# A change to a kernel

A Trainium2 kernel in raw Bass. Each change is traced through the code before it is run; then its result is given, and at the end why.

## The inputs

From the reference program:

~~~python
D_MODEL = 1024
BATCH = 1
SEQ = 512
DEPTH = 1
ROPE_THETA = 10000.0
RMS_EPS = 1e-6
NEG_INF = -1e30
MLA_HEADS = 8
MLA_Q_RANK = 256
MLA_KV_RANK = 128
MLA_NOPE_DIM = 64
MLA_ROPE_DIM = 32
MLA_V_DIM = 64
MLA_QK_DIM = MLA_NOPE_DIM + MLA_ROPE_DIM
MLA_WIDTH = MLA_HEADS * MLA_V_DIM
Q_BLOCK = 128
DIL_CONFIGS = ((128, 1), (512, 4), (2048, 16))
DIL_GROUPS = len(DIL_CONFIGS)
DIL_HEADS_PER_GROUP = 8
DIL_HEAD_DIM = 64
DIL_HEADS = DIL_GROUPS * DIL_HEADS_PER_GROUP
DIL_QKV_WIDTH = DIL_HEADS * DIL_HEAD_DIM
DIL_WIDTH = DIL_HEADS_PER_GROUP * DIL_HEAD_DIM
IN_SPLITS = (MLA_Q_RANK, MLA_KV_RANK, MLA_ROPE_DIM, MLA_WIDTH,
             DIL_QKV_WIDTH, DIL_QKV_WIDTH, DIL_QKV_WIDTH, DIL_WIDTH,
             D_MODEL, D_MODEL)
IN_WIDTH = sum(IN_SPLITS)
GRID_W = 64
MEM_TOKENS = 256
MLSTM_HEADS = 4
MLSTM_QK_DIM = 64
MLSTM_V_DIM = 128
MLSTM_CHUNK = 64
MLSTM_CONV = 5
NA_HEADS = 8
NA_HEAD_DIM = 32
NA_WIN_ROWS = 8
NA_WIN_COLS = 16
MEM_HEADS = 4
MEM_HEAD_DIM = 64
def setup_inputs(seed=0):
    out = dict(first_inputs(seed))
    for name, value in second_inputs(seed + 1).items():
        if name != "x":
            out[name + "_2"] = value
    return out
def setup_inputs(seed=0):
    import zlib
    import numpy as np
    out = dict(_drawn_inputs(seed))
    spreads = {}
    factors = {'attn_norm_g': 8.0,
     'b_gate': 8.0,
     'mla_q_norm_g': 8.0,
     'mla_kv_norm_g': 8.0,
     'conv_b_2': 30.906,
     'b_igate_2': 64.0,
     'g_na_q_2': 6.801,
     'g_na_k_2': 7.307,
     'rpb_2': 28.524,
     'g_mem_2': 6.6,
     'g_mem_q_2': 8.0,
     'g_mem_k_2': 8.0,
     'g_mlstm_2': 7.412}
    for name, (base, spread) in spreads.items():
        noise = np.random.default_rng([zlib.crc32(name.encode()), seed]).standard_normal(out[name].shape)
        drawn = base * np.exp(spread * noise) if base else spread * noise
        out[name] = __import__('jax').numpy.asarray(drawn.astype(out[name].dtype))
    for name, factor in factors.items():
        out[name] = (out[name] * factor).astype(out[name].dtype)
    return out
~~~

## The kernel

This version passes the check below. Parts that the changes do not touch are left out, as marked.

~~~python
import numpy as np
import concourse.bass as bass
from concourse import mybir
F32 = mybir.dt.float32
F32R = mybir.dt.float32r
I32 = mybir.dt.int32
ALU = mybir.AluOpType
ACT = mybir.ActivationFunctionType
AX = mybir.AxisListType
NEG = -1e30
KB = 1024
P = 128
G_QN, G_KVN, G_BG, G_MIX, G_CW, G_CB, G_ML, G_FFN, G_MEM, G_NAQ, G_NAK, G_MQ, G_MK = (
# ... lines 14 to 46 left out
    def wait_ge(self, sem, value):
        if self.met.get(sem.name, 0) < value:
            self.met[sem.name] = value
            self.eng.wait_ge(sem, value)
# ... lines 51 to 54 left out
def merge(main, n_main, side, n_side, lead=0):
    done = k = 0
    while done < min(lead, n_main):
        done += 1
        next(main, None)
    for _ in side:
        k += 1
        while done < n_main * k // n_side:
            done += 1
            next(main, None)
    for _ in main:
        pass
# ... lines 67 to 72 stand in the diff
        self.running = []
    def step(self, m=None):
        new = [] if m is None else [self.chain(m)]
        for g in new + list(self.running):
            if next(g, True):
# ... lines 78 to 89 left out
def program(nc, a, out):
    sems = {}
    def S(name):
        if name not in sems:
            sems[name] = nc.alloc_semaphore(name)
        return sems[name]
# ... lines 96 to 112 left out
    HTH = fixed("HTH", [P, 8, 512], F32R)
    HTL = fixed("HTL", [P, 8, 512], F32R)
    IDENT = fixed("IDENT", [P, P])
# ... lines 116 to 125 left out
    TRIF = nc.alloc_sbuf_tensor_at("TRIF", [P, 512], F32, offset=shared)
    TRIB = nc.alloc_sbuf_tensor_at("TRIB", [P, 512], F32, offset=shared + 2048)
    VT = nc.alloc_sbuf_tensor_at("VT", [P, 7, 256], F32, offset=shared)
    arena = top[0]
    def at(name, kb, shape, dt=F32):
        off = arena + int(kb * KB)
        assert off % 32 == 0
        assert off + 4 * int(np.prod(shape[1:])) <= 229344, name
        return nc.alloc_sbuf_tensor_at(name, shape, dt, offset=off)
    PS = nc.alloc_psum_tensor("PS", [P, 8, 512], F32)
    D = [0, 1, 2, 3]
    A0, A1, AT, AO = 4, 5, 6, 7
# ... lines 138 to 151 left out
    ssn, SSB, HN, RD = sc(12), sc(16), sc(64), sc(16)
# ... lines 153 to 160 left out
    CTH = at("CTH", 65, [P, 3, 512], F32R)
    CTL = at("CTL", 71, [P, 3, 512], F32R)
# ... lines 163 to 189 left out
    maxima_dram = nc.dram_tensor("maxima_rows", [2, 4, 512], F32, kind="Internal").ap()
# ... lines 191 to 195 left out
    ATH = at("ATH", 24.5, [P, 4, 512], F32R)
    ATL = at("ATL", 32.5, [P, 4, 512], F32R)
    YA = at("YA", 89.5, [P, 8, 512])
    X1 = at("X1", 24.5, [P, 4, 1024])
    TS = [at("TS0", 0, [P, 4, 512]), at("TS1", 8, [P, 4, 512])]
    DTH = at("DTH", 73, [P, 4, 512], F32R)
    DTL = at("DTL", 81, [P, 4, 512], F32R)
    MH = at("MH", 40.5, [P, 8, 512], F32R)
    ML = at("ML", 57, [P, 8, 512], F32R)
    MT = at("MT", 0, [P, 2, 1024])
    MTH = at("MTH", 8, [P, 8, 256], F32R)
    MTL = at("MTL", 73, [P, 8, 256], F32R)
    H2 = at("H2", 89.5, [P, 4, 1024])
# ... lines 209 to 224 left out
    ACOL = at("ACOL", 61, [P, 4, 64])
    EMC = at("EMC", 62, [P, 4, 64])
    CI = at("CI", 0, [P, 4, 516])
    QK = at("QK", 8.125, [P, 4, 512])
    V1 = at("V1", 40.5, [P, 4, 516])
    OS = at("OS", 92.5, [P, 4, 512])
# ... lines 231 to 238 stand in the diff
    QMF = at("QMF", 8.125, [P, 2, 512])
    SBW = [at(f"SBW{i}", 8.125 + 2 * i + (0.125 if i > 1 else 0), [P, 512]) for i in range(4)]
    SB = [at(f"SB{i}", 8.125 + i + (0.125 if i > 3 else 0), [P, 256]) for i in range(8)]
# ... lines 242 to 244 left out
    Y = at("Y", 89, [P, 8, 512])
# ... lines 246 to 261 left out
    def gcol(i):
        return GT[:, i:i + 1]
# ... lines 264 to 275 left out
    UNITS, JOB = [], {}
    mm_n = [0]
    def job(key, W, c0, ncols, nk, kind, x, form="t", nb=4, banks=D, tiles=None, keep=None, pack=None, on_pool=False):
        K = W.shape[0] // P
        us = []
        for k0 in range(0, K, nk):
            us.append(len(UNITS))
            UNITS.append(dict(W=W, c0=c0, n=ncols, k0=k0, nk=min(nk, K - k0), pack=pack, pool=on_pool))
        tiles = nb if tiles is None else tiles
        JOB[key] = dict(us=us, nb=nb, banks=banks, kind=kind, x=x, form=form, keep=keep, K=K, mm=mm_n[0], tiles=tiles)
        mm_n[0] += tiles
    def extra_tiles(key, tiles):
        JOB[key] = dict(mm=mm_n[0], tiles=tiles)
        mm_n[0] += tiles
    w_in, w2 = a["w_in"][0], a["w_in_2"][0]
    HT, CTs, ATs, DTs = (HTH, HTL), (CTH, CTL), (ATH, ATL), (DTH, DTL)
# ... lines 292 to 295 left out
    for g in (1, 2, 0):
        for j, c in enumerate("qk"):
            job((c, g), w_in, 928 + 1536 * j + 512 * g, 512, 4, "rope", HT, "f", keep=0)
        if g == 2:
            job(("v", g), w_in, 928 + 3072 + 512 * g, 512, 4, "vturn", HT, "f", keep=0)
        else:
            job(("v", g), w_in, 928 + 3072 + 512 * g, 512, 4, "v", HT, "t" if g == 0 else "t4")
    job("zd", w_in, 5536, 512, 4, "z", HT)
    for n in range(2):
        job(("gm", n), w_in, 6048 + 512 * n, 512, 4, "sig", HT, "f")
    for n in range(2):
        job(("om", n), a["w_o_mla"][0], 512 * n, 512, 4, "times", ATs, "f")
# ... lines 308 to 322 stand in the diff
    projs = [a["w_proj_mlstm_2"][0], a["w_proj_na_2"][0], a["w_proj_mem_2"][0]]
    for n in range(2):
        job(("gt", 0, n), w2, 2576 + 512 * n, 512, 4, "sig", HT, "f")
    for n in range(2):
        job(("pj", 0, n), projs[0], 512 * n, 512, 4, "times", (HMH, HML), "f")
    for n in range(2):
        for j in (1, 2):
            job(("gt", j, n), w2, 2576 + 1024 * j + 512 * n, 512, 4, "sig", HT, "f")
# ... lines 331 to 344 left out
        for key, J in JOB.items():
# ... lines 346 to 362 left out
    for key, J in JOB.items():
# ... lines 364 to 386 left out
    def packed(u, dst):
# ... lines 388 to 390 left out
        if UNITS[u]["pack"] == "uq":
            turned = cols(768, 1024)
# ... lines 393 to 395 left out
    def dense_walk(key, later):
        J = JOB[key]
        for n, u in enumerate(J["us"]):
# ... lines 399 to 401 left out
            for m in range(J["nb"]):
# ... lines 403 to 406 left out
                for k in range(nk):
                    if k:
                        if k == min(2, nk - 1):
                            while len(later) > (later[0][3] if later and nk >= 4 else nk < 4):
                                _, of, i, _ = later.pop(0)
# ... lines 412 to 423 left out
        for _, of, i, _ in later:
# ... lines 425 to 432 left out
    def turned(name, f):
        return S("turned"), TURN[name] + f + 1
    SPLIT, n_split = {}, 0
    for name, n in (("x", 8), ("ct", 3), ("at", 4), ("dt", 4), ("mt", 8), ("h2", 8), ("hm", 4), ("nt", 2), ("em", 2),
                    ("h3", 8)):
        SPLIT[name] = n_split
# ... lines 439 to 441 left out
    def turned_lo(name, f):
        return S("turned_lo"), SPLIT[name] + f + 1
# ... lines 444 to 518 left out
    def tensor_engine():
        held = {b: [] for b in range(8)}
        later = []
        def open_bank(b):
            for sem, value in held[b]:
                pe.wait_ge(sem, value)
# ... lines 525 to 608 left out
        def turn(src, nf, nt, banks, ready, reader, n0=0, of=IDENT):
            for f in range(nf):
                b = banks[f % len(banks)]
                open_bank(b)
                for sem, value in ready:
                    pe.wait_ge(sem, value)
                for t in range(nt):
                    ins = tensor.transpose(PS[:, b, t * P:(t + 1) * P], src(f, t), of[:, :])
                ins.then_inc(S("turned"), 1)
                held[b] = [(S(reader), n0 + f + 1)]
# ... lines 619 to 666 left out
        tensor.transpose(PS[:, 4, 0:8], GA[0:8, :], IDENT[0:8, 0:8]).then_inc(S("turned"), 1)
        held[4] = [(S("gta"), 1)]
# ... lines 669 to 671 left out
        tensor.transpose(PS[:, 5, 0:G_ROWS], GS[0:G_ROWS, :], IDENT[0:G_ROWS, 0:G_ROWS]).then_inc(S("turned"), 1)
        held[5] = [(S("gt"), 1)]
# ... lines 674 to 676 left out
        pe.wait_ge(*turned_lo("ct", 2))
# ... lines 678 to 739 left out
        merge(first_half(), 128, attend(("dil", 0), [(S("roped"), 24), (S("vv"), 12)]), 96, 4)
        drive(dense(("gd", 0)))
        drive(dense(("gd", 1)))
        turn(lambda f, t: OM[:, t, f * P:(f + 1) * P], 4, 4, [4, 5, 6, 7], [(S("gdil"), 4)], "turned_lo", SPLIT["dt"])
        drive(dense(("od", 0)))
# ... lines 745 to 752 stand in the diff
        open_bank(5)
        for kk in range(8):
            pe.wait_ge(*turned_lo("h2", kk))
            ins = mm3(bank(5), WIFH[:, kk, :], WIFL[:, kk, :], HTH[:, kk, :], HTL[:, kk, :], kk == 0, kk == 7)
        ins.then_inc(S("mm"), 1)
        held[5] = [(S("ri"), 1)]
        def gate_rows():
            for _ in range(4):
                yield
            pe.wait_ge(S("bm"), 1)
            open_bank(7)
            for t in range(4):
                tensor.transpose(PS[:, 7, 64 * t:64 * t + 64], RA[0:64, t * P:(t + 1) * P], IDENT[0:64, 0:64])
                ins = tensor.transpose(PS[:, 7, 256 + 64 * t:320 + 64 * t], RF[0:64, t * P:(t + 1) * P],
                                       IDENT[0:64, 0:64])
# ... lines 768 to 781 stand in the diff
            pe.wait_ge(S("v1"), 4)
            pe.wait_ge(S("emc"), 1)
            pe.wait_ge(S("masks_in"), 64)
            n_o = 0
            for h in range(4):
                r = slice(64 * (h % 2), 64 * (h % 2) + 64)
                for i in (0, 2):
                    open_bank(A0)
                    open_bank(A1)
                    for j, b in ((i, A0), (i + 1, A1)):
                        tensor.matmul(bank(b), QK[r, 2 + h // 2, j * P:(j + 1) * P], QK[r, h // 2, :], start=True,
                                      stop=True).then_inc(S("ms"), 1)
                        held[b] = [(S("tw"), 8 * h + 2 * j + 2)]
                    yield
                    yield
                for d in range(2):
                    for t0 in (0, 2):
                        b = (AO, AT)[n_o % 2]
                        n_o += 1
                        open_bank(b)
                        for t in (t0, t0 + 1):
                            ii = list(range(0, t + 1)) if d == 0 else list(range(t, 4))
                            for i in ii:
                                pe.wait_ge(S("tw"), 8 * h + 2 * i + d + 1)
                                ins = tensor.matmul(PS[:, b, 129 * (t - t0):129 * (t - t0) + 129],
                                                    WT[:, 4 * d + i, t * P:(t + 1) * P],
                                                    V1[:, i, 129 * h:129 * h + 129], start=i == ii[0], stop=i == ii[-1])
# ... lines 809 to 815 stand in the diff
        for j in range(4):
            b = (6, 7)[j % 2]
            open_bank(b)
# ... lines 819 to 824 left out
            ins.then_inc(S("turned"), 1)
# ... lines 826 to 857 left out
        for r in range(2):
# ... lines 859 to 861 left out
            us = JOB["dn", r]["us"]
# ... lines 863 to 881 left out
    def scalar_engine():
        later = []
        steps = [0] * len(UNITS)
        def split_step(u):
            U, q = UNITS[u], steps[u]
            steps[u] = 5 if U["pack"] else q + 1
            if U["pack"] or q < 4:
                act.wait_ge(*raw_in(u))
                if u >= NHL:
                    act.wait_ge(S(USED[u - NHL][0]), USED[u - NHL][1])
            if U["pack"]:
                for src, dst in packed(u, weight_views(u)[0]):
                    scalar.activation(dst, src, ACT.Copy).then_inc(S("hi"), 1)
            elif q < 4:
                c = quarter(u, q)
                scalar.activation(WH[u % NHL][:, c], RAW[u % NRAW][:, c], ACT.Copy).then_inc(S("hi"), 1)
# ... lines 898 to 900 left out
        def split_out(dst, src, name, f, g=1.0):
            act.wait_ge(*turned(name, f))
            scalar.activation(dst, src, ACT.Copy, scale=g).then_inc(S("turned_hi"), 1)
        def rope_rows(key, m, rows):
            e, b = ROPE[key] + m, JOB[key]["banks"][m]
            scale = 0.125 if key[0] == "q" else 1.0
            for q in rows:
                src = q ^ 1
                ins = scalar.activation(T1[32 * q:32 * q + 32, e % 2, :], PS[32 * src:32 * src + 32, b, :], ACT.Copy,
                                        scale=scale)
            return ins
        def tile(key, m):
# ... lines 913 to 915 left out
            if kind == "cq":
                act.wait_ge(S("xn"), 4)
                scalar.activation(CT[:, m, :], PS[:, b, 0:416], ACT.Copy).then_inc(S("ct"), 1)
# ... lines 919 to 926 left out
            elif kind == "v":
                if key[1] == 0:
                    act.wait_ge(S("attended"), BASE["dil", 2])
                scalar.activation(QKV[key[1]][2][:, m, :], bank(b), ACT.Copy).then_inc(S("vv"), 1)
            elif kind == "vturn":
                act.wait_ge(S("mq_dve"), 8)
                scalar.activation(permuted(T3[:, m % 2, :], 2), natural(bank(b), 2), ACT.Copy).then_inc(S("vx"), 1)
            elif kind == "sig":
                if key[0] == "gm":
# ... lines 936 to 938 left out
                    dst, bias = YA[:, 4 * key[1] + m, :], gcol(G_BG + 4 * key[1] + m)
                elif key[0] == "gd":
# ... lines 941 to 943 left out
                    dst, bias = TS[key[1]][:, m, :], gcol(G_BG + 8 + 4 * key[1] + m)
                elif key[1] == 0:
                    act.wait_ge(S("hg"), 4)
                    dst, bias = Y[:, 4 * key[2] + m, :], 0.0
                else:
# ... lines 949 to 953 left out
                    dst, bias = TSb[key[1] - 1][:, m, :], 0.0
                scalar.activation(dst, bank(b), ACT.Sigmoid, bias=bias).then_inc(S("sig"), 1)
            elif kind == "res" and key[0] == "out":
                n, c = key[1], slice(512 * key[1], 512 * key[1] + 512)
                i = RES[key] + m
                for x, ready, src in ((0, "res", X1), (1, "xf", H2)):
# ... lines 960 to 962 left out
                    scalar.activation(JUNK[x][:, :], src[:, m, c], ACT.Square,
                                      accum_out=SSB[:, 4 * m + 2 * n + x:4 * m + 2 * n + x + 1]).then_inc(S("sq"), 1)
            elif kind == "res":
                n, c = key[1], slice(512 * key[1], 512 * key[1] + 512)
                act.wait_ge(S("res"), RES[key] + m + 1)
                scalar.activation(H3[:, m, c], X1[:, m, c], ACT.Square,
                                  accum_out=ss3[:, 2 * m + n:2 * m + n + 1]).then_inc(S("sq_ffn"), 1)
            elif kind == "kvm":
                scalar.activation(KM[:, m, :], PS[:, b, 0:256], ACT.Copy)
                scalar.activation(VM[:, m, :], PS[:, b, 256:512], ACT.Copy).then_inc(S("km"), 1)
            elif kind == "conv":
                scalar.activation(CI[:, m, 2:514], bank(b), ACT.Copy).then_inc(S("ci"), 1)
            elif kind == "v1":
                act.wait_ge(S("edges"), 3)
                scalar.activation(V1[:, m, :].rearrange("p (h c) -> p h c", h=4)[:, :, 0:128],
                                  bank(b).rearrange("p (h c) -> p h c", h=4), ACT.Copy).then_inc(S("v1"), 1)
# ... lines 979 to 993 left out
        def end(key, m):
# ... lines 995 to 1002 left out
            elif kind == "plus":
# ... lines 1004 to 1011 left out
                scalar.activation(hi, src, ACT.Copy).then_inc(S("merged_hi"), 1)
# ... lines 1013 to 1017 left out
            elif kind == "up":
# ... lines 1019 to 1022 left out
                scalar.activation(UH[:, i % 16, :], TR[:, m, :], ACT.Copy).then_inc(S("uhi"), 1)
        def dense(key):
            for what, u, m, k in dense_walk(key, later):
                if what == "step":
                    yield
                elif what == "take":
                    split_all(u)
                elif what == "split":
                    if u < len(UNITS) and steps[u] < 5:
                        split_step(u)
                elif what == "tile":
                    tile(u, m)
                elif what == "end":
                    end(u, m)
# ... lines 1037 to 1039 left out
        def attend(name, ready):
# ... lines 1041 to 1043 left out
            for what, i in attention_walk(len(A["lots"])):
# ... lines 1045 to 1063 left out
                elif what == "turn":
                    if COPY[name, i][0] == "pT_act":
# ... lines 1066 to 1069 left out
                        scalar.activation(et[:, c], PS[:, AT, c], ACT.Copy).then_inc(S("pT_act"), 1)
                elif name == ("dil", 0) and lot["last"]:
                    act.wait_ge(S("attended"), n)
                    scalar.activation(N0[:, lot["qt"], 0:512], bank(AO), ACT.Copy).then_inc(S("n0"), 1)
        scalar.dma_start(GA[0:8, :], a["attn_norm_g"].rearrange("o (r c) -> (o r) c", c=P)).then_inc(S("ga_in"), 16)
        scalar.dma_start(CC[:, :], a["k_cols"]).then_inc(S("cc_in"), 16)
        scalar.dma_start(POSI[:, :], a["positions"].partition_broadcast(P).rearrange("q o s -> q (o s)")).then_inc(
# ... lines 1077 to 1086 left out
        def trig():
            for i, (arg, kk, cosT, sinT) in enumerate(((ANGC, KKC, COSC, SINC), (ANG, KK, COS4, SIN4), (ANG, KK, COS, SIN))):
# ... lines 1089 to 1096 left out
                scalar.activation(cosT[full], kk[full], ACT.Sin, scale=-1.0, bias=HPI).then_inc(S("cos"), 1)
# ... lines 1098 to 1118 left out
        for pr in range(4):
            act.wait_ge(*mm("uq", pr))
            scalar.activation(MQ[0:64, 2 * pr, :], PS[0:64, pr, :], ACT.Copy, scale=qn_scale).then_inc(S("mq_act"), 1)
        split_all(u + 2)
        for pr in range(4):
            act.wait_ge(*mm("ukv", pr))
            scalar.activation(MK[0:64, 2 * pr, :], PS[0:64, pr, :], ACT.Copy).then_inc(S("mk_act"), 1)
        for t in (0, 2):
            act.wait_ge(*mm("ukv", 4 + t))
            scalar.activation(MV[:, t, :], bank(4 + t), ACT.Copy).then_inc(S("mk_act"), 1)
        for g in range(2):
            for j in (0, 2):
                act.wait_ge(S("q_rope"), g + 1)
                scalar.activation(MQ[64:96, 4 * g + j, :], T3[32 * j:32 * j + 32, g, :], ACT.Copy).then_inc(S("mq_act"), 1)
# ... lines 1133 to 1157 left out
        for f in range(4):
            split_out(DTH[:, f, :], bank(4 + f), "dt", f)
        drive(dense(("od", 0)))
        drive(dense(("od", 1)))
        end_deferred()
        act.wait_ge(S("mem_in"), 16)
        act.wait_ge(S("summed"), PLUS["od", 1] + 4)
        for t in range(2):
# ... lines 1166 to 1174 stand in the diff
        act.wait_ge(S("if_in"), 16)
        wv = WIF[:, :, :].rearrange("p k (q h) -> p k q h", h=4)
        hv = WIFH[:, :, :].rearrange("p k (q h) -> p k q h", h=32)[:, :, :, 0:4]
        scalar.activation(hv, wv, ACT.Copy).then_inc(S("wif_hi"), 1)
# ... lines 1179 to 1184 stand in the diff
            scalar.activation(RI[:, :], bank(5), ACT.Identity, bias=IFB).then_inc(S("ri"), 1)
            act.wait_ge(S("ri"), 1)
            k = act.keep(scalar.activation(RF[64:128, :], RI[64:128, :], ACT.Abs))
            act.wait_ge(act.own, k)
            k = act.keep(scalar.activation(RF[64:128, :], RF[64:128, :], ACT.Exp, scale=-1.0))
            act.wait_ge(act.own, k)
            scalar.activation(RF[64:128, :], RF[64:128, :], ACT.Ln, bias=1.0).then_inc(S("lf"), 1)
            for _ in range(4):
                yield
            act.wait_ge(S("bm"), 1)
            for d in range(2):
                scalar.dma_start(maxima_dram[d], RM[32 * d:32 * d + 4, :]).then_inc(S("maxima_out"), 16)
            act.wait_ge(*turned("rows", 0))
            act.wait_ge(S("acol"), 1)
# ... lines 1199 to 1233 stand in the diff
                        n_o += 1
                        act.wait_ge(S("mo"), n_o)
                        if n_o > 4:
                            act.wait_ge(S("ha"), n_o - 4)
                        pv = PS[:, b, 0:258].rearrange("p (t c) -> p t c", t=2)
# ... lines 1239 to 1247 stand in the diff
            act.wait_ge(*turned("qf", f))
            scalar.activation(by_cols(QF[:, f, :]), by_rows(bank([6, 7, 4, 5][f])), ACT.Copy,
                              scale=gcol(G_NAQ if f < 2 else G_NAK)).then_inc(S("qf"), 1)
        for f in range(2):
            act.wait_ge(*turned("qmf", f))
            scalar.activation(QMF[:, f, :], bank(4 + f), ACT.Copy, scale=gcol(G_MQ)).then_inc(S("qmf"), 1)
        for j in range(4):
            n = min(2, 7 - 2 * j)
            act.wait_ge(*turned("vt", j))
            scalar.activation(VT[:, 2 * j:2 * j + n, :], PS[:, (6, 7)[j % 2], 0:256 * n].rearrange("p (i c) -> p i c", i=n),
                              ACT.Copy).then_inc(S("vt"), 1)
# ... lines 1259 to 1299 left out
    def vector_engine():
# ... lines 1301 to 1303 left out
        def split_step(u):
            U, q = UNITS[u], steps[u]
            steps[u] = 5 if U["pack"] else q + 1
            if U["pack"]:
                dve.wait_ge(*rounded(u, U["parts"] - 1))
                wh, wl = weight_views(u)
                for (src, lo), (_, hi) in zip(packed(u, wl), packed(u, wh)):
                    vector.tensor_tensor(lo, src, hi.bitcast(F32), ALU.subtract).then_inc(S("lo_dve"), 1)
            elif q and not U["pool"]:
                c = quarter(u, q - 1)
                dve.wait_ge(*rounded(u, q - 1))
                vector.tensor_tensor(WL[u % NHL][:, c], RAW[u % NRAW][:, c], WH[u % NHL][:, c].bitcast(F32),
                                     ALU.subtract).then_inc(S("lo_dve"), 1)
# ... lines 1317 to 1319 left out
        def split_out(dst, src, hi, name, f, g=1.0):
            dve.wait_ge(*turned_hi(name, f))
            vector.scalar_tensor_tensor(dst, src, g, hi.bitcast(F32), ALU.mult, ALU.subtract).then_inc(S("turned_lo"), 1)
# ... lines 1323 to 1338 left out
        def tile(key, m):
# ... lines 1340 to 1364 left out
            elif kind == "res":
# ... lines 1366 to 1369 left out
                else:
                    dve.wait_ge(S("x1_new"), 4)
                vector.tensor_tensor(X1[:, m, c], X1[:, m, c], bank(b), ALU.add).then_inc(S("res"), 1)
                if key[0] == "out":
                    dve.wait_ge(S("res"), RES[key] + m + 1)
                    dve.wait_ge(S("fg_in"), 16)
                    vector.tensor_tensor(H2[:, m, c], X1[:, m, c], FG[:, c], ALU.mult).then_inc(S("xf"), 1)
# ... lines 1377 to 1390 left out
            elif kind == "naqk":
                dve.wait_ge(S("naqk"), m + 1)
# ... lines 1393 to 1396 left out
        def end(key, m):
            kind = JOB[key]["kind"]
            if kind == "plus":
# ... lines 1400 to 1405 left out
                vector.tensor_tensor(lo, src, hi.bitcast(F32), ALU.subtract).then_inc(S("merged_lo"), 1)
# ... lines 1407 to 1419 left out
        def dense(key):
            for what, u, m, k in dense_walk(key, later):
                if what == "step":
                    yield
                elif what == "take":
                    split_all(u)
                elif what == "split":
                    if u < len(UNITS) and steps[u] < 5:
                        split_step(u)
                elif what == "tile":
                    tile(u, m)
                elif what == "end":
                    end(u, m)
# ... lines 1433 to 1564 left out
        dve.wait_ge(*turned("kr", 0))
# ... lines 1566 to 1661 left out
        for t in range(2):
            dve.wait_ge(S("scales"), SCALES["mem"] + t + 1)
            vector.tensor_scalar(MT[:, t, :], MT[:, t, :], ssn[:, 8 + t:9 + t], None, ALU.mult).then_inc(S("mn"), 1)
        def between(m):
            yield
            dve.wait_ge(S("r1_r2"), m + 1)
            dve.wait_ge(S("xf"), 4 + m + 1)
            vector.tensor_scalar(H2[:, m, :], H2[:, m, :], SSB[:, 4 * m + 2:4 * m + 3], SSB[:, 4 * m + 3:4 * m + 4],
# ... lines 1670 to 1678 stand in the diff
        wv = WIF[:, :, :].rearrange("p k (q h) -> p k q h", h=4)
        hv = WIFH[:, :, :].rearrange("p k (q h) -> p k q h", h=32)[:, :, :, 0:4]
        lv = WIFL[:, :, :].rearrange("p k (q h) -> p k q h", h=32)[:, :, :, 0:4]
        dve.wait_ge(S("wif_hi"), 1)
        vector.tensor_tensor(lv, wv, hv.bitcast(F32), ALU.subtract).then_inc(S("wif_lo"), 1)
        drive(dense("kvm"))
# ... lines 1685 to 1691 left out
        def gate_rows():
            yield
            fwd, bwd = slice(0, 4), slice(32, 36)
            dve.wait_ge(S("lf"), 1)
            k = dve.keep(vector.scalar_tensor_tensor(RL[0:64, :], RI[64:128, :], 0.0, RF[64:128, :], ALU.min, ALU.subtract))
            for x in (RZ, RA, RM, RF):
                k = dve.keep(vector.memset(x[0:64, :], 0.0))
            dve.wait_ge(dve.own, k)
            vector.tensor_tensor_scan(RF[fwd, :], RL[fwd, :], RZ[fwd, :], 0.0, ALU.add, ALU.add)
            k = dve.keep(vector.tensor_tensor_scan(rev(RF[bwd, :]), rev(RL[bwd, :]), RZ[bwd, :], 0.0, ALU.add, ALU.add))
            yield
            dve.wait_ge(dve.own, k)
            k = dve.keep(vector.tensor_tensor(RA[0:64, :], RI[0:64, :], RF[0:64, :], ALU.subtract))
            dve.wait_ge(dve.own, k)
            vector.tensor_tensor_scan(RM[fwd, :], RA[fwd, :], RA[fwd, :], -3e38, ALU.max, ALU.max)
            k = dve.keep(vector.tensor_tensor_scan(rev(RM[bwd, :]), rev(RA[bwd, :]), rev(RA[bwd, :]), -3e38, ALU.max, ALU.max))
            yield
            dve.wait_ge(dve.own, k)
            vector.tensor_tensor(RF[0:64, :], RF[0:64, :], RM[0:64, :], ALU.add).then_inc(S("bm"), 1)
            yield
# ... lines 1712 to 1751 stand in the diff
                        b, q = (AO, AT)[n_o % 2], n_o % 4
                        n_o += 1
                        pv = PS[:, b, 0:258].rearrange("p (t c) -> p t c", t=2)
                        rd, ri = RD[:, 4 * q:4 * q + 2], RD[:, 4 * q + 2:4 * q + 4]
                        dve.wait_ge(S("rd"), n_o)
                        k = dve.keep(vector.tensor_tensor(rd.unsqueeze(2), rd.unsqueeze(2),
                                                          EMC[:, t0:t0 + 2, 32 * d + h:32 * d + h + 1], ALU.max))
# ... lines 1759 to 1761 left out
                        if d == 0:
                            ins = vector.tensor_tensor(HA[:, t0:t0 + 2, h * P:(h + 1) * P], pv[:, :, 0:128],
                                                       ri.unsqueeze(2).broadcast_to([P, 2, P]), ALU.mult)
                        else:
                            dve.wait_ge(S("ha"), 4 * h + t0 // 2 + 1)
                            for t in (t0, t0 + 1):
                                dst = HA[:, t, h * P:(h + 1) * P]
                                ins = vector.scalar_tensor_tensor(dst, pv[:, t - t0, 0:128], ri[:, t - t0:t - t0 + 1], dst,
# ... lines 1770 to 1776 stand in the diff
            dve.wait_ge(S("ha"), 16)
            for t in range(4):
                head_scale(HA[:, t, :], 4, 128, *head_rms(HA[:, t, :], 4, 128)).then_inc(S("han"), 1)
                for _ in range(4):
                    next(g)
# ... lines 1782 to 1817 left out
        for r in range(2):
# ... lines 1819 to 1821 left out
            us = JOB["dn", r]["us"]
# ... lines 1823 to 1833 left out
    def gpsimd_engine():
        later = []
        steps = [0] * len(UNITS)
        def split_step(u):
            U, q = UNITS[u], steps[u]
            steps[u] = 5 if U["pack"] else q + 1
            if q and U["pool"]:
                c = quarter(u, q - 1)
                pool.wait_ge(*rounded(u, q - 1))
                gpsimd.tensor_tensor(WL[u % NHL][:, c], RAW[u % NRAW][:, c], WH[u % NHL][:, c].bitcast(F32),
                                     ALU.subtract).then_inc(S("lo_pool"), 1)
# ... lines 1845 to 1892 left out
        def dense(key):
            for what, u, m, k in dense_walk(key, later):
                if what == "step":
                    yield
                elif what == "take":
                    split_all(u)
                elif what == "split":
                    if u < len(UNITS) and steps[u] < 5:
                        split_step(u)
                elif what == "tile":
                    tile(u, m)
                elif what == "end":
                    end(u, m)
# ... lines 1906 to 1995 left out
        def between(m):
# ... lines 1997 to 2011 left out
            pool.wait_ge(S("r1_r2"), m + 1)
            gpsimd.tensor_tensor(f, f, r2, ALU.mult).then_inc(S("root"), 1)
# ... lines 2014 to 2021 stand in the diff
        gpsimd.memset(WIFL[:, :, :].bitcast(F32), 0.0).then_inc(S("wif_zero"), 1)
        drive(dense("kvm"))
        for t in range(2):
            head_rstd(t, 4, 64)
        pool.wait_ge(*mm_end("wif"))
# ... lines 2027 to 2041 stand in the diff
            g = dense(("gt", 0, 0))
            for t in range(4):
                head_rstd(10 + t, 4, 128)
# ... lines 2045 to 2047 left out
                for _ in range(4):
# ... lines 2049 to 2076 left out
    def sync_engine():
        sync.dma_start(IDENT[:, :], a["k_ident"]).then_inc(S("ident_in"), 16)
# ... lines 2079 to 2094 left out
        def residual():
            sp.wait_ge(*mm_end(("om", 1)))
            sync.dma_start(X1[:, :, :], xin).then_inc(S("x1_in"), 16)
        def final_gain():
            sp.wait_ge(*mm_end(("od", 1)))
            sync.dma_start(FG[:, :], a["final_norm_g"].partition_broadcast(P)).then_inc(S("fg_in"), 16)
        def memory():
            sp.wait_ge(S("merged_lo"), 4)
            sync.dma_start(MT[:, :, :], a["mem_2"].rearrange("b (t p) d -> p (b t) d", p=P)).then_inc(S("mem_in"), 16)
        def second_layer():
            sp.wait_ge(*mm_end(("od", 1)))
            sync.dma_start(WIF[:, :, :], w2[:, 1536:1552].rearrange("(k p) n -> p k n", p=P)).then_inc(S("if_in"), 16)
# ... lines 2107 to 2110 left out
            sync.dma_start(TRIF[:, :], a["k_trif"]).then_inc(S("masks_in"), 16)
            sync.dma_start(TRIB[:, :], a["k_trib"]).then_inc(S("masks_in"), 16)
# ... lines 2113 to 2115 left out
        def tables():
            sp.wait_ge(S("by_row"), 8 * 16)
            sp.wait_ge(*turned("hm", 3))
# ... lines 2119 to 2124 left out
        before = {1: gains, 6: band, JOB["gd", 1]["us"][0]: residual, JOB["out", 1]["us"][0]: final_gain, JOB["out", 1]["us"][1]: memory,
                  JOB["kvm"]["us"][0]: second_layer, JOB["pj", 0, 0]["us"][0]: tables, 8: relative}
        for u, U in enumerate(UNITS):
            if u in before:
                before[u]()
            if u >= NRAW:
                sp.wait_ge(*rest_of(u - NRAW, UNITS[u - NRAW]["parts"] - 1))
            sync.dma_start(raw_view(u), U["W"][U["k0"] * P:(U["k0"] + U["nk"]) * P, U["c0"]:U["c0"] + U["n"]].rearrange(
                "(k p) n -> p k n", p=P)).then_inc(S(f"raw{u % NRAW}"), 16)
        for t in range(4):
            for n in range(2):
                c = slice(512 * n, 512 * n + 512)
                sp.wait_ge(S("acc"), 8 + 2 * t + n + 1)
                sync.dma_start(yout[:, t, c], X1[:, t, c]).then_inc(S("y_out"), 16)
# ... lines 2139 to 2159 left out
~~~

## The check

Each version is built for the chip and then run in the instruction-level simulator with its race detector on. The run must end, and the outputs must be finite and agree with the reference within bounds. A version can fail by a data race, a semaphore race, a deadlock, NaN or inf, wrong values, a read of memory that it has not written, or a refusal by the build. The simulator fills memory that was never written with NaN and refuses most reads of bytes that still belong to an earlier tile. The race detector takes semaphore waits and drains, with what follows from them, as order. Queue order serves between TensorE's matmuls and transposes, except in the row-tile case below; on another engine it does not order a compute instruction's write after an earlier compute instruction's read, whatever the distance. It also counts as data races, when nothing orders them, two engines on one PSUM bank and 32-partition quadrant, reads included; two matmuls from different row tiles of one tiling mode into one bank and quadrant; and two Pool instructions in which different Q7 cores both read or both write the same 16 partitions, the cores being counted from each operand's start partition. A wait on an engine's compute instruction covers its earlier compute instructions. Most reads of SBUF or PSUM bytes last written under another tensor's name are refused, padding included.

## Change 1, to the kernel above

~~~diff
--- before.py
+++ after.py
@@ -67,6 +67,9 @@
 def drive(gen):
     for _ in gen:
         pass
+def advance(gen, n):
+    for _ in range(n):
+        next(gen)
 class Staged:
     def __init__(self, chain):
         self.chain = chain
@@ -231,8 +234,8 @@
     SG = at("SG", 87, [P, 512])
     NAQK = at("NAQK", 0, [P, 4, 512])
     VF = at("VF", 100.5, [P, 2, 512])
-    MB = at("MB", 65, [P, 2, 512])
-    XE = at("XE", 69, [P, 2, 512])
+    MB = at("MB", 65, [P, 4, 512])
+    XD = at("XD", 63, [P, 2, 2, P])
     WT = at("WT", 73, [P, 8, 512])
     HA = at("HA", 49, [P, 4, 512])
     QF = at("QF", 73, [P, 4, 512])
@@ -308,15 +311,14 @@
     for n in range(2):
         job(("gd", n), w_in, 7072 + 512 * n, 512, 4, "sig", HT, "f", on_pool=True)
     for n in range(2):
-        job(("od", n), a["w_o_dil"][0], 512 * n, 512, 4, "plus", DTs, "f", keep=0, on_pool=n == 0)
+        job(("od", n), a["w_o_dil"][0], 512 * n, 512, 4, "plus", DTs, "f", keep=0)
     for n in range(2):
-        job(("out", n), a["w_out"][0], 512 * n, 512, 4, "res", (MH, ML), on_pool=n == 0)
-    job("kvm", a["w_mem_kv_2"][0], 0, 512, 4, "kvm", (MTH, MTL), nb=2, banks=[4, 5], on_pool=True)
-    UNITS[JOB["kvm"]["us"][0]]["pool"] = False
+        job(("out", n), a["w_out"][0], 512 * n, 512, 4, "res", (MH, ML))
+    job("kvm", a["w_mem_kv_2"][0], 0, 512, 4, "kvm", (MTH, MTL), nb=2, banks=[4, 5])
     extra_tiles("wif", 1)
-    job("qkm", w2, 0, 512, 4, "conv", HT, "f", keep=1, on_pool=True)
-    job("vm", w2, 512, 512, 4, "v1", HT, on_pool=True)
     job("omg", w2, 1024, 512, 4, "os", HT)
+    job("qkm", w2, 0, 512, 4, "conv", HT, "f", keep=1)
+    job("vm", w2, 512, 512, 4, "v1", HT)
     job("naqk", w2, 1552, 512, 4, "naqk", HT, keep=2)
     job("nqm", w2, 2320, 256, 8, "nqm", HT, keep=1)
     job("nav", w2, 2064, 256, 8, "nav", HT, "f", nb=2)
@@ -745,8 +747,20 @@
         drive(dense(("od", 1)))
         end_deferred()
         drive(dense(("out", 0)))
-        turn(lambda f, t: MT[:, t, f * P:(f + 1) * P], 8, 2, [4, 5, 6, 7], [(S("mn"), 2)], "turned_lo", SPLIT["mt"])
-        drive(dense(("out", 1)))
+        def memory_turned(fs):
+            pe.wait_ge(S("mn"), 2)
+            for f in fs:
+                b = 4 + f % 4
+                open_bank(b)
+                for t in range(2):
+                    ins = tensor.transpose(PS[:, b, t * P:(t + 1) * P], MT[:, t, f * P:(f + 1) * P], IDENT[:, :])
+                ins.then_inc(S("turned"), 1)
+                held[b] = [turned_lo("mt", f)]
+        memory_turned(range(4))
+        g = dense(("out", 1))
+        advance(g, 16)
+        memory_turned(range(4, 8))
+        drive(g)
         drive(dense("kvm"))
         turn(lambda f, t: H2[:, t, f * P:(f + 1) * P], 8, 4, [0, 1, 2, 3, 6, 7], [(S("h2"), 4)], "turned_lo", SPLIT["h2"])
         pe.wait_ge(S("wif_lo"), 1)
@@ -768,14 +782,14 @@
             ins.then_inc(S("turned"), 1)
             held[7] = [(S("emc"), 1)]
             yield
-        def qk_and_v():
-            yield from dense("qkm")
-            yield from dense("vm")
-        merge(qk_and_v(), 64, gate_rows(), 5, 8)
+        def first_products():
+            for key in ("omg", "qkm", "vm"):
+                yield from dense(key)
+        merge(first_products(), 96, gate_rows(), 8, 8)
         end_deferred()
         turn(lambda f, t: KM[:, t, f * P:(f + 1) * P], 2, 2, [4, 6], [(S("kn"), 2)], "kmt")
         def side_jobs():
-            for key in ("omg", "naqk", "nqm", "nav"):
+            for key in ("naqk", "nqm", "nav"):
                 yield from dense(key)
         def recurrence():
             pe.wait_ge(S("qk"), 4)
@@ -809,7 +823,7 @@
                         ins.then_inc(S("mo"), 1)
                         held[b] = [(S("rd"), n_o), (S("ha"), n_o)]
                         yield
-        merge(side_jobs(), 112, recurrence(), 32)
+        merge(side_jobs(), 80, recurrence(), 32, 8)
         end_deferred()
         turn(lambda f, t: NAQK[:, t, f * P:(f + 1) * P], 4, 4, [6, 7, 4, 5], [(S("nq"), 4)], "qf")
         turn(lambda f, t: QMT[:, t, f * P:(f + 1) * P], 2, 4, [4, 5], [(S("qm"), 4)], "qmf")
@@ -1166,9 +1180,13 @@
             scalar.activation(H2[:, t, :], MT[:, t, :], ACT.Square, accum_out=ssn[:, 8 + t:9 + t]).then_inc(S("squares"), 1)
         drive(dense(("out", 0)))
         act.wait_ge(S("merged_lo"), 8)
-        for f in range(8):
+        for f in range(4):
             split_out(MTH[:, f, :], PS[:, 4 + f % 4, 0:256], "mt", f, gcol(G_MEM + f))
-        drive(dense(("out", 1)))
+        g = dense(("out", 1))
+        advance(g, 16)
+        for f in range(4, 8):
+            split_out(MTH[:, f, :], PS[:, 4 + f % 4, 0:256], "mt", f, gcol(G_MEM + f))
+        drive(g)
         for u in JOB["kvm"]["us"]:
             split_all(u)
         act.wait_ge(S("wif_zero"), 2)
@@ -1179,6 +1197,9 @@
         drive(dense("kvm"))
         for f in range(8):
             split_out(HTH[:, f, :], bank([0, 1, 2, 3, 6, 7][f % 6]), "h2", f, gcol(G_MIX + f))
+        act.wait_ge(S("root"), 4)
+        for m in range(4):
+            scalar.activation(X1[:, m, :], H2[:, m, :], ACT.Copy, scale=SSB[:, 4 * m + 1:4 * m + 2]).then_inc(S("x1_new"), 1)
         def gate_rows():
             act.wait_ge(*mm("wif", 0))
             act.wait_ge(S("ifb_in"), 64)
@@ -1199,35 +1220,58 @@
             scalar.activation(EMC[:, :, :], PS[:, 7, 256:512].rearrange("p (t c) -> p t c", t=4), ACT.Exp,
                               scale=-1.0).then_inc(S("emc"), 1)
             yield
-        def qk_and_v():
-            yield from dense("qkm")
-            yield from dense("vm")
-        merge(qk_and_v(), 64, gate_rows(), 5, 8)
+        def first_products():
+            for key in ("omg", "qkm", "vm"):
+                yield from dense(key)
+        merge(first_products(), 96, gate_rows(), 8, 8)
         end_deferred()
         for f in range(2):
             act.wait_ge(*turned("kmt", f))
             scalar.activation(KMT[:, f, :], PS[:, (4, 6)[f], 0:256], ACT.Copy, scale=gcol(G_MK)).then_inc(S("kmt"), 1)
         def side_jobs():
-            for key in ("omg", "naqk", "nqm", "nav"):
+            for key in ("naqk", "nqm", "nav"):
                 yield from dense(key)
         def maxima(h, d):
+            slot = 2 * (h % 2) + d
+            if h >= 2:
+                act.wait_ge(S("xexp"), 4 * (h - 1))
+                act.wait_ge(S("xarg"), 4 * (h - 1))
+            scalar.dma_start(MB[:, slot, :], maxima_dram[d, h].partition_broadcast(P)).then_inc(S(f"maxima_in{slot}"), 16)
+        def weights(h, i):
+            fwd, bwd = 2 * (h % 2), 2 * (h % 2) + 1
+            c = slice(i * P, (i + 1) * P)
             if h:
-                act.wait_ge(S("xarg"), 8 * (h - 1) + 6 + d + 1)
-            scalar.dma_start(MB[:, d, :], maxima_dram[d, h].partition_broadcast(P)).then_inc(S(f"maxima_in{d}"), 16)
+                act.wait_ge(S("mo"), 4 * (h - 1) + 2)
+            act.wait_ge(S(f"maxima_in{fwd}"), 16 * (h // 2 + 1))
+            if i < 3:
+                scalar.activation(WT[:, i, (i + 1) * P:512], MB[:, fwd, (i + 1) * P:512], ACT.Exp, scale=-1.0,
+                                  bias=ACOL[:, i, h:h + 1])
+            if h:
+                act.wait_ge(S("mo"), 4 * (h - 1) + 4)
+            act.wait_ge(S(f"maxima_in{bwd}"), 16 * (h // 2 + 1))
+            if i:
+                scalar.activation(WT[:, 4 + i, 0:i * P], MB[:, bwd, 0:i * P], ACT.Exp, scale=-1.0,
+                                  bias=ACOL[:, i, 32 + h:33 + h])
+            n = 4 * h + i
+            act.wait_ge(S("xarg"), n + 1)
+            both = WT[:, :, c].rearrange("p (d i) c -> p i d c", d=2)[:, i]
+            scalar.activation(both, XD[:, n % 2, :, :], ACT.Exp, scale=-1.0).then_inc(S("xexp"), 1)
         def recurrence():
             act.wait_ge(S("maxima_out"), 32)
-            maxima(0, 0)
-            maxima(0, 1)
-            n_x = n_o = 0
+            for h in range(2):
+                for d in range(2):
+                    maxima(h, d)
+            act.wait_ge(S("acol"), 1)
+            n_o = 0
             for h in range(4):
                 for i in range(4):
-                    for d in range(2):
-                        w = 512 - i * P if d == 0 else (i + 1) * P
-                        x = n_x % 2
-                        n_x += 1
-                        act.wait_ge(S("xarg"), n_x)
-                        scalar.activation(XE[:, x, 0:w], XE[:, x, 0:w], ACT.Exp, scale=-1.0).then_inc(S("xexp"), 1)
+                    if i % 2 == 0:
+                        weights(h, i)
+                        weights(h, i + 1)
                     yield
+                if h < 2:
+                    maxima(h + 2, 0)
+                    maxima(h + 2, 1)
                 for d in range(2):
                     for t0 in (0, 2):
                         b, q = (AO, AT)[n_o % 2], n_o % 4
@@ -1239,9 +1283,7 @@
                         scalar.activation(RD[:, 4 * q:4 * q + 2].unsqueeze(2), pv[:, :, 128:129], ACT.Abs).then_inc(
                             S("rd"), 1)
                         yield
-                    if h < 3:
-                        maxima(h + 1, d)
-        merge(side_jobs(), 112, recurrence(), 32)
+        merge(side_jobs(), 80, recurrence(), 32, 8)
         end_deferred()
         act.wait_ge(S("ha"), 16)
         for f in range(4):
@@ -1670,9 +1712,13 @@
                                  ALU.mult, ALU.mult).then_inc(S("h2"), 1)
         norms = Staged(between)
         drive(dense(("out", 0)))
-        for f in range(8):
+        for f in range(4):
             split_out(MTL[:, f, :], PS[:, 4 + f % 4, 0:256], MTH[:, f, :], "mt", f, gcol(G_MEM + f))
-        drive(dense(("out", 1)))
+        g = dense(("out", 1))
+        advance(g, 16)
+        for f in range(4, 8):
+            split_out(MTL[:, f, :], PS[:, 4 + f % 4, 0:256], MTH[:, f, :], "mt", f, gcol(G_MEM + f))
+        drive(g)
         for u in JOB["kvm"]["us"]:
             split_all(u)
         norms.finish()
@@ -1712,40 +1758,44 @@
             dve.wait_ge(*turned("rows", 0))
             vector.tensor_copy(ACOL[:, :, :], PS[:, 7, 0:256].rearrange("p (t c) -> p t c", t=4)).then_inc(S("acol"), 1)
             yield
-        def qk_and_v():
-            yield from dense("qkm")
-            yield from dense("vm")
+        def first_products():
+            for key in ("omg", "qkm", "vm"):
+                yield from dense(key)
         dve.wait_ge(*mm_end("wif"))
-        merge(qk_and_v(), 64, gate_rows(), 5, 8)
+        merge(first_products(), 96, gate_rows(), 8, 8)
         end_deferred()
         def side_jobs():
-            for key in ("omg", "naqk", "nqm", "nav"):
+            for key in ("naqk", "nqm", "nav"):
                 yield from dense(key)
         def recurrence():
             dve.wait_ge(S("masks_in"), 64)
             dve.wait_ge(S("emc"), 1)
             dve.wait_ge(S("qk"), 4)
-            BIG = [TRIF, TRIB]
-            n_x = n_o = 0
+            n_o = 0
+            def diagonal(n):
+                h, i = n // 4, n % 4
+                c = slice(i * P, (i + 1) * P)
+                if n >= 2:
+                    dve.wait_ge(S("xexp"), n - 1)
+                for d, big in ((0, TRIF[:, 0:P]), (1, TRIB[:, 384:512])):
+                    slot = 2 * (h % 2) + d
+                    dve.wait_ge(S(f"maxima_in{slot}"), 16 * (h // 2 + 1))
+                    ins = vector.scalar_tensor_tensor(XD[:, n % 2, d, :], MB[:, slot, c],
+                                                      ACOL[:, i, 32 * d + h:32 * d + h + 1], big, ALU.subtract, ALU.max)
+                ins.then_inc(S("xarg"), 1)
+            diagonal(0)
+            diagonal(1)
             for h in range(4):
                 for i in range(4):
-                    b = (A0, A1)[i % 2]
+                    n = 4 * h + i
+                    dve.wait_ge(S("xexp"), n + 1)
+                    dve.wait_ge(S("ms"), n + 1)
                     for d in range(2):
-                        t0, t1 = (i * P, 512) if d == 0 else (0, (i + 1) * P)
-                        w, x = t1 - t0, n_x % 2
-                        big = BIG[0][:, 0:w] if d == 0 else BIG[1][:, 512 - w:512]
-                        n_x += 1
-                        dve.wait_ge(S(f"maxima_in{d}"), 16 * (h + 1))
-                        if n_x > 2:
-                            dve.wait_ge(S("tw"), n_x - 2)
-                        vector.scalar_tensor_tensor(XE[:, x, 0:w], MB[:, d, t0:t1], ACOL[:, i, 32 * d + h:32 * d + h + 1],
-                                                    big, ALU.subtract, ALU.max).then_inc(S("xarg"), 1)
-                        dve.wait_ge(S("xexp"), n_x)
-                        dve.wait_ge(S("ms"), 4 * h + i + 1)
-                        if h:
-                            dve.wait_ge(S("mo"), 4 * (h - 1) + 2 * d + 2)
-                        vector.tensor_tensor(WT[:, 4 * d + i, t0:t1], XE[:, x, 0:w], PS[:, b, t0:t1], ALU.mult).then_inc(
-                            S("tw"), 1)
+                        c = slice(i * P, 512) if d == 0 else slice(0, (i + 1) * P)
+                        vector.tensor_tensor(WT[:, 4 * d + i, c], WT[:, 4 * d + i, c], PS[:, (A0, A1)[i % 2], c],
+                                             ALU.mult).then_inc(S("tw"), 1)
+                    if n + 2 < 16:
+                        diagonal(n + 2)
                     yield
                 for d in range(2):
                     for t0 in (0, 2):
@@ -1770,7 +1820,7 @@
                                                                   ALU.mult, ALU.add)
                         ins.then_inc(S("ha"), 1)
                         yield
-        merge(side_jobs(), 112, recurrence(), 32)
+        merge(side_jobs(), 80, recurrence(), 32, 8)
         end_deferred()
         def first_branch():
             g = dense(("gt", 0, 0))
@@ -2014,8 +2064,6 @@
         norms = Staged(between)
         drive(dense(("out", 0)))
         drive(dense(("out", 1)))
-        for _ in range(3):
-            split_step(JOB["kvm"]["us"][1])
         norms.finish()
         pool.wait_ge(*mm_end(("out", 1)))
         gpsimd.memset(WIFH[:, :, :].bitcast(F32), 0.0).then_inc(S("wif_zero"), 1)
@@ -2027,15 +2075,11 @@
         gpsimd.memset(CI[:, :, 0:2], 0.0).then_inc(S("edges"), 1)
         gpsimd.memset(CI[:, :, 514:516], 0.0).then_inc(S("edges"), 1)
         gpsimd.memset(V1[:, :, :].rearrange("p t (h c) -> p t h c", h=4)[:, :, :, 128:129], 1.0).then_inc(S("edges"), 1)
+        drive(dense("omg"))
         drive(dense("qkm"))
         drive(dense("vm"))
         end_deferred()
-        pool.wait_ge(S("h2"), 4)
-        pool.wait_ge(S("root"), 4)
-        for m in range(4):
-            gpsimd.tensor_scalar(X1[:, m, :], H2[:, m, :], SSB[:, 4 * m + 1:4 * m + 2], None, ALU.mult).then_inc(
-                S("x1_new"), 1)
-        for key in ("omg", "naqk", "nqm", "nav"):
+        for key in ("naqk", "nqm", "nav"):
             drive(dense(key))
         end_deferred()
         def first_branch():
~~~

### Trace

1. Hunks in order.
 - `advance` helper added.
 - `MB` grows to four slots at 65, `XE` goes, and `XD` [P,2,2,128] appears at 63.
 - Jobs: `on_pool` is dropped from od, out, kvm, qkm and vm. `omg` moves ahead of `qkm`.
 - PE, ACT and DVE: the `mt` transposes and splits are divided 4+4 around step 16 of `("out", 1)`, on banks 4 to 7.
 - PE, ACT and DVE: `omg` joins `first_products`, merged as (96, 8 side, lead 8). The side jobs become 80 steps with lead 8.
 - ACT takes over `x1_new` from Pool. ACT also writes exponentials straight into `WT`, and there are four `maxima_in{slot}` semaphores.
 - DVE computes only the diagonal blocks into `XD`, then multiplies `WT` in place.
 - Pool loses three kvm split steps and the X1 scaling, and drives `omg` first.

2. Space. `MB` takes 4·512·4 = 8 KiB, 65 to 73, ending where `WT` (73 to 89) starts. `XD` takes 2 KiB, 63 to 65, and `EMC` ends at 63. The printed tensor that covers 63 to 73 earlier is `ML` (57 to 73), last read by the `out` matmuls. The first MB DMA and the first XD write both follow `wif` and the gate rows, which come after those matmuls on PE. Lines 209 to 224 are left out, so a hidden tensor at 63 cannot be checked.

3. Split transposes. Does 16 land at the same place on each engine? One job is 2 units × 4 tiles × 4 k = 32 steps, so 16 is the end of the first unit. No `res` tile has finished there. PE fills banks 4 to 7 for f=0..3 with `held[b] = [turned_lo("mt", f)]`. For f=4 it opens bank 4 on turned_lo of f=0, which DVE raised before its own `advance`. ACT's `split_out` for f=4 waits on turned f=4, which PE issues after step 16 and which needs only first-unit weights. `out` increments no `turned`, so the counts stay 1..8 past the base. No cycle is seen.

4. Pool removal. The lo halves now come from DVE through `elif q and not U["pool"]`. DVE still runs `split_all(u)` for kvm, and Pool's split step does nothing when the flag is false. The removed three steps carried no wait of their own. The `parts` and `rest_of` code is left out and appears to be derived from the flags. The new job order omg, qkm, vm, naqk agrees with the order in which all four engines drive them, so `mm` counts agree.

5. `x1_new` on ACT. It reads H2, written by DVE with `h2`. ACT has just passed turned of h2, and PE waited `(S("h2"), 4)` before transposing. The scale `SSB[...4m+1]` is covered by `act.wait_ge(S("root"), 4)`. Pool raises root in `between`, finished before the `wif_zero` memsets that ACT already waited on, so no hang. ACT writes X1 over its own earlier Square reads, which queue order would not protect. Those raised `sq`, needed for the statistics behind `r1_r2` and so for root. DVE's X1 reads precede `xf`, and then h2. The new write is earlier than before, so X1 is live during conv and gates. Printed tensors live there include CI 0 to 8, QK 8 to 16 and V1 from 40.5, while X1 is 24.5 to 40.5.

6. OS (92.5 to 100.5) lies inside H2 (89.5 to 105.5), and `omg` is now early. Can OS overwrite H2 before X1 is made? The `os` tile's wait is left out. In the old order its PSUM reader also wrote those bytes after another engine's read, so some semaphore was needed, and `x1_new` is the signal which the printed code raises for it. ACT raises all four before any `omg` tile. H2 was live during conv in the old order, so conv scratch cannot sit where OS now is live.

7. MB slots. h=0 uses 0,1; h=1 uses 2,3; both go out first after `maxima_out` 32. h=2 reuses 0,1 after `xexp` ≥ 4 and `xarg` ≥ 4, that is after both engines' reads for h=0. h=3 waits 8 and 8. The waits are 16 for h<2 and 32 afterwards. Each slot has its own semaphore, and `xarg` 4 shows DVE's waits for 16 have passed, so no semaphore race arises.

8. Indices. `WT[:, :, c].rearrange("p (d i) c -> p i d c", d=2)[:, i]` gives rows i and 4+i, shape [P,2,128], equal to `XD[:, n % 2]`. For i=0 forward ACT fills 128:512 and the diagonal 0:128; backward only the diagonal. For i=3 forward only 384:512; backward 0:384 plus the diagonal. DVE multiplies slices iP:512 and 0:(i+1)P, all written. `TRIF[:, 0:P]` and `TRIB[:, 384:512]` are the old diagonal columns. Away from the diagonal the running maximum already includes the column's value, so MB−a ≥ 0. The dropped max therefore changes nothing if the mask is zero or very negative there.

9. Handshakes. XD n goes to slot n%2. `dve.wait_ge(S("xexp"), n - 1)` for n=2 is 1, the ACT read of n=0. ACT waits `xarg` n+1. The three ACT writes of a block end in the one that increments `xexp`, and its wait covers the earlier ones. For h=1 forward WT waits mo ≥ 2 and backward ≥ 4, with four `mo` per head. PE had waited on `tw`, so DVE's old accesses are covered as well. ACT reads ACOL behind `acol`; DVE has it through `emc`.

10. Deadlock by hand. Side step 1: PE issues ms 1,2; ACT needs xarg 1,2, from the two diagonals ahead of the loop; DVE does n=0, then diagonal(2). Step 2 gives diagonal(3). Step 3: ACT needs xarg 3,4, present. Middle: diagonal(8) comes at n=6 and needs slot 0 at 32, sent by ACT after head 0's loop. diagonal(12) at n=10 needs the h=3 DMA, sent after head 1's loop. Last: n=15 issues none. PE reopens A0 on tw 2 after step 1. No cycle.

11. ACT now writes WT without its own wait on `qk`. SG (87 to 89) lies in WT row 7. Row 7 is first written in weights(0,3), after ACT waited xarg 3 for n=2, and DVE passed `qk` 4 before any xarg. Rows 0 and 1 may be written earlier, where the printed old users MTL and DTH are dead: ACT has consumed the kvm matmuls.

12. NAQK (0 to 8) covers CI, and lead 8 starts naqk before PE's `pe.wait_ge(S("qk"), 4)`. Its tiles end only in the second unit, past step 16. Main step 9 comes at k=4, after that PE wait, so the tile's `mm` implies qk. The counts 96 = 3·32 and 80 = 112−32 agree.

13. Operands: DVE's in-place multiply has one PSUM input and SBUF output; the ACT exponentials off the diagonal take [P,1] biases from SBUF. VT overwrites the masks only after `ha` 16. No fault was found. The riskiest access is ACT's write into WT over the previous head's data, closed by the `mo` waits. What stays open is the hidden `os` wait and hidden tensors near 63 and in 24.5 to 40.5. The forecast is a pass.

Verdict before the run: it passes the check (chance of passing: 75 in 100).

### Result

The version passed the check. It also gave the right result on a Trainium2 chip.

## Why change 1 passed

A near version failed with a data race:

~~~text
PsumBankConflict: PSUM bank conflict (core 0): Activation READ(PS) and the earlier PE WRITE(PS) both use PSUM bank 4, partitions 0-31, and nothing orders them: the earlier instruction is PE instruction #2670 and engine Activation is only synchronized with PE instructions through #2668.
Prior Instruction I-3379 :  PE Matmult out=[dt.float32@PS_set+2432:[[4096, 128], [1, 128]]] in=[dt.float32@IDENT_58_set:[[128, 128], [1, 128]], dt.float32@MT_123_set+1152:[[2048, 128], [1, 128]]] start_tensor_calc=True stop_tensor_calc=True is_transpose=True tile_size=(128, 128) tile_position=(0, 0)  update:S[turned]++1
[cut]
~~~

From that version to this one (the hunks that bear on the fault; one other is left out):

~~~diff
--- before.py
+++ after.py
@@ -745,15 +748,18 @@
         end_deferred()
         drive(dense(("out", 0)))
-        pe.wait_ge(S("mn"), 2)
-        for f in range(8):
-            b = 4 + f // 2
-            if f % 2 == 0:
+        def memory_turned(fs):
+            pe.wait_ge(S("mn"), 2)
+            for f in fs:
+                b = 4 + f % 4
                 open_bank(b)
-            for t in range(2):
-                c = 256 * (f % 2) + t * P
-                ins = tensor.transpose(PS[:, b, c:c + P], MT[:, t, f * P:(f + 1) * P], IDENT[:, :])
-            ins.then_inc(S("turned"), 1)
-            held[b] = [turned_lo("mt", f)]
-        drive(dense(("out", 1)))
+                for t in range(2):
+                    ins = tensor.transpose(PS[:, b, t * P:(t + 1) * P], MT[:, t, f * P:(f + 1) * P], IDENT[:, :])
+                ins.then_inc(S("turned"), 1)
+                held[b] = [turned_lo("mt", f)]
+        memory_turned(range(4))
+        g = dense(("out", 1))
+        advance(g, 16)
+        memory_turned(range(4, 8))
+        drive(g)
         drive(dense("kvm"))
         turn(lambda f, t: H2[:, t, f * P:(f + 1) * P], 8, 4, [0, 1, 2, 3, 6, 7], [(S("h2"), 4)], "turned_lo", SPLIT["h2"])
@@ -1175,7 +1181,11 @@
         drive(dense(("out", 0)))
         act.wait_ge(S("merged_lo"), 8)
-        for f in range(8):
-            split_out(MTH[:, f, :], PS[:, 4 + f // 2, 256 * (f % 2):256 * (f % 2) + 256], "mt", f, gcol(G_MEM + f))
-        drive(dense(("out", 1)))
+        for f in range(4):
+            split_out(MTH[:, f, :], PS[:, 4 + f % 4, 0:256], "mt", f, gcol(G_MEM + f))
+        g = dense(("out", 1))
+        advance(g, 16)
+        for f in range(4, 8):
+            split_out(MTH[:, f, :], PS[:, 4 + f % 4, 0:256], "mt", f, gcol(G_MEM + f))
+        drive(g)
         for u in JOB["kvm"]["us"]:
             split_all(u)
@@ -1703,7 +1713,11 @@
         norms = Staged(between)
         drive(dense(("out", 0)))
-        for f in range(8):
-            split_out(MTL[:, f, :], PS[:, 4 + f // 2, 256 * (f % 2):256 * (f % 2) + 256], MTH[:, f, :], "mt", f, gcol(G_MEM + f))
-        drive(dense(("out", 1)))
+        for f in range(4):
+            split_out(MTL[:, f, :], PS[:, 4 + f % 4, 0:256], MTH[:, f, :], "mt", f, gcol(G_MEM + f))
+        g = dense(("out", 1))
+        advance(g, 16)
+        for f in range(4, 8):
+            split_out(MTL[:, f, :], PS[:, 4 + f % 4, 0:256], MTH[:, f, :], "mt", f, gcol(G_MEM + f))
+        drive(g)
         for u in JOB["kvm"]["us"]:
             split_all(u)
~~~

The easiest place to break is the reuse of PSUM banks 4 to 7 for the eight `mt` transposes. `b = 4 + f % 4` puts f=0 to 3 in separate banks. ACT waits for `turned` of its f, while PE's next transposes go to another bank. At f=4 bank 4 comes back, and `open_bank(b)` waits on `held[b] = [turned_lo("mt", f)]` from f=0. DVE raises that after its own read, and that read waits on `turned_hi`, so ACT's read is also over.

The near version used `b = 4 + f // 2` and opened the bank only when `f % 2 == 0`. Its message fits: PS+2432 is 2048+384, bank 4, column 384, and MT+1152 is t=1, f=1. That is the second transpose of f=1, PE #2670. ACT was synchronized only through #2668, which fits the increment of f=0. The reader is therefore very likely ACT's `split_out` of f=0 on columns 0 to 255 of the same bank; the message does not print its columns.

The message reports the conflict by bank and partitions, and the Trainium skill's page "PSUM — Partial Sum Buffer" gives the rule: two engines must be ordered per bank and 32-partition quadrant, and disjoint columns do not help. The passing kernel before the change was protected by `turn` with banks `[4, 5, 6, 7]`. The run on the chip was also right.

The trace in hindsight. The forecast was right. Step 3 decided it, through `open_bank` at f=4 and `held[b] = [turned_lo("mt", f)]`. It did not ask whether f+1 shares the bank ACT is reading, which is where the near version failed.

Step 2, "The printed tensor that covers 63 to 73 earlier is ML": `CTH` (65 to 71) and `CTL` (71 to 77) overlap it too. Step 4, "The removed three steps carried no wait of their own": before the change kvm's second unit was on Pool, so two of the three steps waited on `rounded` and issued a subtraction, which DVE does now. Step 5, "CI 0 to 8, QK 8 to 16": they are 0 to 8.0625 and 8.125 to 16.125. Step 9, "The three ACT writes of a block": there are two for i=0 and i=3. Step 11, "Rows 0 and 1 may be written earlier": only row 0 precedes `xarg` 1, which already implies `qk` 4. `CTL` (71 to 77) is a printed old user of these rows too.

Step 6 rested on the unseen `os` wait, step 8 on unprinted mask contents, step 2 on hidden tensors. The pass leaves no fault there that the check detects, and the values held on the chip.

To carry over. When transposes are regrouped over PSUM banks, check for each f whether PE's next write falls in the bank that ACT or DVE is released to read. Disjoint columns of one bank and quadrant still need an order.
